# A change to a kernel

A Trainium2 kernel in raw Bass. Each change is traced through the code before it is run; then its result is given, and at the end why.

## The inputs

From the reference program:

~~~python
D_MODEL = 1024
BATCH = 1
SEQ = 512
DEPTH = 1
RET_HEADS = 8
RET_DK = 64
RET_DV = 128
RET_CHUNK = 128
DIFF_HEADS = 8
DIFF_DK = 64
DIFF_DV = 2 * DIFF_DK
Q_BLOCK = 128
EPS = 1e-6
RET_QK = RET_HEADS * RET_DK
RET_V = RET_HEADS * RET_DV
DIFF_QK = DIFF_HEADS * 2 * DIFF_DK
DIFF_V = DIFF_HEADS * DIFF_DV
IN_SPLITS = (RET_QK, RET_QK, RET_V, RET_V, DIFF_QK, DIFF_QK, DIFF_V, DIFF_V, D_MODEL, D_MODEL)
N_IN = 2 * RET_QK + 2 * RET_V + 2 * DIFF_QK + 2 * DIFF_V + 2 * D_MODEL
D_MIX = D_MODEL
A_HEAD_DIM = 64
A_HEADS = (D_MIX // 2) // A_HEAD_DIM
A_WIDTH = A_HEADS * A_HEAD_DIM
DILATED_PATTERNS = ((128, 1), (512, 4), (2048, 16))
BLOCK = 128
B_HEADS = 8
QK_NOPE_DIM = 64
QK_ROPE_DIM = 32
V_HEAD_DIM = (D_MIX - A_WIDTH) // B_HEADS
B_WIDTH = B_HEADS * V_HEAD_DIM
Q_LORA_RANK = 256
KV_LORA_RANK = 128
ROPE_THETA = 10000.0
REL_BUCKETS = 32
REL_MAX_DISTANCE = 2048
IN_COLS = sum(IN_SPLITS_2)
_drawn_inputs = setup_inputs
def setup_inputs(seed=0):
    out = dict(first_inputs(seed))
    for name, value in second_inputs(seed + 1).items():
        if name != "x":
            out[name + "_2"] = value
    return out
def setup_inputs(seed=0):
    import zlib
    import numpy as np
    out = dict(_drawn_inputs(seed))
    spreads = {}
    factors = {'norm_g': 3.206,
     'ret_norm_g': 8.0,
     'diff_q_norm_g': 8.0,
     'diff_k_norm_g': 8.0,
     'diff_lq1': 200.0,
     'diff_lk1': 53.648,
     'diff_lq2': 8.0,
     'diff_lk2': 8.0,
     'diff_sub_norm_g': 8.0,
     'rel_bias_2': 8.0,
     'norm_gain_2': 6.105,
     'a_q_gain_2': 8.0,
     'a_k_gain_2': 8.0,
     'q_c_gain_2': 8.0,
     'kv_c_gain_2': 8.0,
     'qn_gain_2': 8.0,
     'qr_gain_2': 8.0,
     'kn_gain_2': 8.0,
     'kr_gain_2': 8.0}
    for name, (base, spread) in spreads.items():
        noise = np.random.default_rng([zlib.crc32(name.encode()), seed]).standard_normal(out[name].shape)
        drawn = base * np.exp(spread * noise) if base else spread * noise
        out[name] = __import__('jax').numpy.asarray(drawn.astype(out[name].dtype))
    for name, factor in factors.items():
        out[name] = (out[name] * factor).astype(out[name].dtype)
    return out
~~~

## The kernel

This version passes the check below. Parts that the changes do not touch are left out, as marked.

~~~python
from contextlib import ExitStack
import numpy as np
import concourse.bass as bass
from concourse import mybir
F32 = mybir.dt.float32
F32R = mybir.dt.float32r
I32 = mybir.dt.int32
ALU = mybir.AluOpType
ACT = mybir.ActivationFunctionType
AX = mybir.AxisListType
P = 128
S = 512
D = 1024
# ... lines 14 to 17 left out
RH, RDK, RDV = 8, 64, 128
H, DK, DV = 8, 64, 128
N_IN = 9216
A_W = 512
QL, KVL, ROPE, NOPE = 256, 128, 32, 64
IN2 = 4 * A_W + QL + KVL + ROPE + A_W
LAM_INIT = 0.8 - 0.6
MLA_K = NOPE + ROPE
RAW_SLOTS, CHUNK = 2, 2
SPLIT_SLOTS = 4
NCOL = 44
# ... lines 29 to 55 left out
NG = len(GROUPS)
NK = [g[3] for g in GROUPS]
SLAB0 = [sum(NK[:i]) for i in range(NG)]
GROUP_OF = [g for g in range(NG) for _ in range(NK[g])]
CHUNKS = [(g, k, min(CHUNK, NK[g] - k)) for g in range(NG) for k in range(0, NK[g], CHUNK)]
CHUNK_OF = [c for c, (_, _, n) in enumerate(CHUNKS) for _ in range(n)]
CHUNK_START = [SLAB0[g] + k for g, k, _ in CHUNKS]
# ... lines 63 to 67 left out
G_QD, G_DIFF, G_DIFF0, G_DIFF1 = 10, 13, 13, 19
HEAD_NORM = {10: 0, 11: 1024, 14: 512, 15: 1536, 25: 0, 26: 512}
TURNED = {G_RET_OUT: 8, G_DIFF_OUT: 16}
TURN0 = {g: KD * i for i, g in enumerate(TURNED)}
# ... lines 72 to 86 stand in the diff
    n = s - RET_SLAB
    return divmod(n, 4) if 0 <= n < RET_STEPS else (None, None)
def in_diff(g):
    return G_DIFF0 <= g <= G_DIFF1
HEAD_STEPS = 3 * (4 * H + 2) + 1
HEADS_FIRST = 23
def heads_slot_of(g, k):
    return TT * (SLAB0[g] + k - SLAB0[G_VALUES])
# ... lines 95 to 156 left out
def build(nc, a):
    with ExitStack() as ctx:
        def sb(name, shape, dt, scope=ctx):
            return scope.enter_context(nc.sbuf_tensor(name, shape, dt))
        def sem(name):
            return ctx.enter_context(nc.semaphore(name))
        with ExitStack() as scope:
            ret_f = sb("ret_f", [P, 2, 2, S], F32, scope)
            st_f = sb("st_f", [P, 2, 3, P], F32, scope)
            kd_f = sb("kd_f", [P, 2, 3, P], F32, scope)
        x_sb = sb("x_sb", [P, TT, D], F32)
        hT_hi = sb("hT_hi", [P, KD, S], F32R)
        hT_lo = sb("hT_lo", [P, KD, S], F32R)
# ... lines 170 to 173 left out
        with ExitStack() as scope:
            z_sb = sb("z_sb", [P, TT, 3072], F32, scope)
        with ExitStack() as scope:
            oT_hi = sb("oT_hi", [P, KD, S], F32R, scope)
            oT_lo = sb("oT_lo", [P, KD, S], F32R, scope)
            sg_sb = sb("sg_sb", [P, KD, S], F32, scope)
        with ExitStack() as scope:
            sb("o_place", [P, 2 * KD, S], F32R, scope)
            m_hi = sb("m_hi", [P, KD // 2, S], F32R, scope)
            m_lo = sb("m_lo", [P, KD // 2, S], F32R, scope)
        with ExitStack() as scope:
            z_ret = sb("z_ret", [P, TT, 2048], F32, scope)
        sb("z_place", [P, TT, 3072], F32)
# ... lines 187 to 196 stand in the diff
            cT_hi = sb("cT_hi", [P, 3, S], F32R, scope)
            cT_lo = sb("cT_lo", [P, 3, S], F32R, scope)
            rms_row = sb("rms_row", [P, S], F32, scope)
        with ExitStack() as scope:
            prob = sb("prob", [P, 2, 2, S], F32, scope)
        sb("c_place", [P, 7, S], F32)
        pT = sb("pT", [P, 2, 2, S], F32)
        bias = sb("bias", [P, 3, S], F32)
        dist = sb("dist", [P, S], F32)
# ... lines 206 to 208 left out
        cols = sb("cols", [P, NCOL], F32)
        small = sb("small", [P, 36], F32)
        rope_g = sb("rope_g", [P, 2, ROPE], F32)
        lam_v = sb("lam_v", [P, 4, DK], F32)
# ... lines 213 to 236 left out
        rms_dram = nc.dram_tensor("rms_dram", [2, S], F32)
        Z = [ctx.enter_context(nc.psum_tensor(f"Z{i}", [P, 512], F32)) for i in range(4)]
        A = [ctx.enter_context(nc.psum_tensor(f"A{i}", [P, 512], F32)) for i in range(4)]
        kdec_c, qdec_c, chunk_c, freq_c = small[:, 0:8], small[:, 8:16], small[:, 16:20], small[:, 20:36]
        rms_ready, rms_out, rms_in_row = sem("rms_ready"), sem("rms_out"), sem("rms_in_row")
        mix_tanh, m_high, m_low = sem("mix_tanh"), sem("m_high"), sem("m_low")
        x2_high, x2_low, x2_square, x2_sum, x2_mm = (sem(n) for n in ("x2_high", "x2_low", "x2_square", "x2_sum", "x2_mm"))
        pair_out, pair_gated, pair_hi, pair_lo = sem("pair_out"), sem("pair_gated"), sem("pair_hi"), sem("pair_lo")
        h_turned, h_qk, h_mm, h_max, h_exp = sem("h_turned"), sem("h_qk"), sem("h_mm"), sem("h_max"), sem("h_exp")
        h_inv, h_pt, h_pt_out, h_o = sem("h_inv"), sem("h_pt"), sem("h_pt_out"), sem("h_o")
        row_spread, row_turned, row_evicted, pair_first = (sem(n) for n in ("row_spread", "row_turned", "row_evicted", "pair_first"))
        w_first, x_hi, x_lo = sem("w_first"), sem("x_hi"), sem("x_lo")
        x_loaded = [sem(f"x_loaded{t}") for t in range(TT)]
        xt_loaded = [sem(f"xt_loaded{i}") for i in range(5)]
        q_scaled = sem("q_scaled")
        g_loaded, c_loaded, d_loaded, warm = sem("g_loaded"), sem("c_loaded"), sem("d_loaded"), sem("warm")
        x_again, causal_in, row_out = sem("x_again"), sem("causal_in"), sem("row_out")
        dil_in = [sem(f"dil_in{i}") for i in range(4)]
        out_done = sem("out_done")
        raw_ready = [sem("raw_ready0"), sem("raw_ready1")]
        hi_ready, lo_ready, slab_used, z_ready = sem("hi_ready"), sem("lo_ready"), sem("slab_used"), sem("z_ready")
        z_by_act, z_by_dve, th_ready, th_used = sem("z_by_act"), sem("z_by_dve"), sem("th_ready"), sem("th_used")
        t_ready, t_hi, t_lo = sem("t_ready"), sem("t_hi"), sem("t_lo")
        sq_ready, sq_used, src_ready = sem("sq_ready"), sem("sq_used"), sem("src_ready")
        acc_ready = sem("acc_ready")
        cols_ready, lam_dots, lam_exps, lam_ready = sem("cols_ready"), sem("lam_dots"), sem("lam_exps"), sem("lam_ready")
        row_mm, row_ready, o_normed = sem("row_mm"), sem("row_ready"), sem("o_normed")
        gated, head_normed = sem("gated"), sem("head_normed")
# ... lines 265 to 271 stand in the diff
        p_t, p_out, o_mm, o_out = sem("p_t"), sem("p_out"), sem("o_mm"), sem("o_out")
        lat_square, lat_summed = sem("lat_square"), sem("lat_summed")
        trig_in, trig, latent = sem("trig_in"), sem("trig"), sem("latent")
        dve_chain, pool_chain = sem("dve_chain"), sem("pool_chain")
# ... lines 276 to 282 left out
        def slab_freed(eng, s):
            g = GROUP_OF[s]
            if s == SLAB0[g] + NK[g] - 1:
# ... lines 286 to 290 left out
            return sgd_sb if g > G_DIFF else sg_sb
        def block_of(g, t):
            return GROUPS[g][5] // P + t
        def mixed(k):
# ... lines 295 to 300 stand in the diff
        sin_k = lam_v[:, 0, :].rearrange("p (t f) -> p t f", t=TT)
        cos_k = lam_v[:, 1, :].rearrange("p (t f) -> p t f", t=TT)
        sin_q, cos_q = ([gateT[:, 2, 128 * j + 64 * i:128 * j + 64 * (i + 1)].rearrange("p (t f) -> p t f", t=TT)
                         for i in range(2)] for j in range(2))
        q4 = z_sb[:, :, Z_QLAT:Z_QLAT + 768].rearrange("p t (h e) -> p t h e", h=H)
        def turn_gain(g, k):
            return cols[:, TURNED[g] + k:TURNED[g] + k + 1]
# ... lines 308 to 314 left out
        def head_rows(p, j):
            return slice(DK * j, DK * (j + 1)) if p < H // 2 else slice(0, MLA_K)
# ... lines 317 to 332 left out
        def row_bank(p):
            return A[3] if p < H - 1 else A[0]
        def score_columns(i, shared):
            c0 = P if shared and i == 1 else 0
            return slice(c0, c0 + P * (i + 1))
        def head_bias(slot):
            return bias[:, slot, :] if slot < 3 else gateT[:, 7, :]
# ... lines 340 to 347 left out
        def _(sp):
            def chunk(c):
                g, k, n = CHUNKS[c]
                name, col, width = GROUPS[g][0:3]
                if c >= RAW_SLOTS:
                    sp.wait_ge(lo_ready, CHUNK_START[c - RAW_SLOTS] + CHUNKS[c - RAW_SLOTS][2])
                src = a[name][P * k:P * (k + n), col:col + width].rearrange("(s p) c -> p s c", p=P)
                sp.dma_start(raw[:, c % RAW_SLOTS, 0:n, 0:width], src).then_inc(raw_ready[c % RAW_SLOTS], 16)
            def x_turned(k, n):
                src = a["xT"][P * k:P * (k + n), :].rearrange("(s p) c -> p s c", p=P)
# ... lines 358 to 363 stand in the diff
            x_turned(1, 1)
            chunk(1)
            x_turned(2, 2)
# ... lines 367 to 370 left out
            for t in range(TT):
                sp.dma_start(x_sb[:, t, :], a["x"][0, P * t:P * (t + 1), :]).then_inc(x_loaded[t], 16)
            chunk(4)
            sp.dma_start(ident[:, :], a["c_ident"]).then_inc(c_loaded, 16)
            sp.dma_start(small[:, :], a["c_small"]).then_inc(c_loaded, 16)
            sp.dma_start(onehot, a["c_onehot"]).then_inc(d_loaded, 16)
            sp.dma_start(logc, a["c_logc"]).then_inc(d_loaded, 16)
            sp.dma_start(rel_b[:, :], a["rel_bias_2"]).then_inc(d_loaded, 16)
            sp.dma_start(decay[:, :, :], a["c_decay"].rearrange("p (h n) -> p h n", h=RH)).then_inc(d_loaded, 16)
            sp.dma_start(dist[:, :], a["c_alibi"]).then_inc(d_loaded, 16)
            sp.dma_start(rope_g[:, :, :], a["rope_gains"].to_broadcast([P, 2, ROPE])).then_inc(d_loaded, 16)
            sp.dma_start(lam_v[:, :, :], a["lam_vectors"].to_broadcast([P, 4, DK])).then_inc(d_loaded, 16)
            sp.dma_start(pos_i[:, :], a["positions"]).then_inc(d_loaded, 16)
            for c in range(5, len(CHUNKS)):
                g, k, n = CHUNKS[c]
                if g == G_LAM and k == 6:
# ... lines 387 to 392 stand in the diff
                    for i in range(TT):
                        src = a["xT"][2 * P * i:2 * P * (i + 1), :].rearrange("(s p) c -> p s c", p=P)
                        sp.dma_start(x2T[:, 2 * i:2 * i + 2, :], src).then_inc(x_again, 16)
                if g == G_LAYER2 and k == 0:
                    sp.wait_ge(bias_r, H)
                    sp.dma_start(dist[:, :], a["c_causal"]).then_inc(causal_in, 16)
                for p, at in enumerate(((G_LAYER2 + 1, 4), (G_LAYER2 + 1, 4), (G_GATES, 4), (G_GATES + 1, 0))):
                    if (g, k) == at:
                        if p < 2:
                            sp.wait_ge(s_max, 8 * H)
                            sp.wait_ge(x2_sum, 1)
                        else:
                            sp.wait_ge(h_max, 8 * (p - 1))
                        for j in range(2):
                            v = bias_dram[2 * p + j, 0:S]
                            shifted = bass.AP(tensor=v.tensor, offset=640 * (2 * p + j), ap=[[1, P], [1, S]])
                            slot = 2 * (p % 2) + j
                            sp.dma_start(head_bias(slot), shifted).then_inc(dil_in[slot], 16)
                chunk(c)
            for i in range(2):
                for t in range(TT):
                    sp.wait_ge(z_by_dve, dve_evacs[NG - 2 + i] + t + 1)
                    kb = block_of(NG - 2 + i, t)
                    sp.dma_start(a["out"][P * kb:P * (kb + 1), :], x2T[:, kb, :]).then_inc(out_done, 16)
            sp.wait_ge(out_done, 16 * 2 * TT)
        @block.scalar
        def _(act):
# ... lines 420 to 431 left out
            def take(g, t):
# ... lines 433 to 435 left out
                if kind == "queryT":
                    act.copy(qT[:, t, :], Z[t][:, :]).then_inc(z_by_act, 1)
                elif kind == "copy":
# ... lines 439 to 442 left out
                    elif NORMED_INPUT[g]:
                        layer = int(g >= G_LAYER2)
                        act.wait_ge(rms_ready, layer + 1)
                        act.activation((z_ret if g < G_RET else z_sb)[:, t, arg:arg + width], Z[t][:, 0:width], ACT.Copy,
                                       scale=rms[:, layer, 0, t:t + 1]).then_inc(z_by_act, 1)
# ... lines 448 to 451 left out
                elif kind == "gate_d":
# ... lines 453 to 458 left out
                    act.activation(tmp[:, t % 2, :], Z[t][:, :], ACT.Tanh,
                                   scale=rms[:, 0, 1, t:t + 1]).then_inc(gd_tanh, 1)
                elif kind in ("gate", "gateT"):
                    if kind == "gateT":
# ... lines 463 to 465 left out
                        act.activation(tmp[:, t % 2, :], gateT[:, arg // P + t, :], ACT.Tanh,
                                       scale=0.5).then_inc(th_ready, 1)
                    else:
                        if count["th"] >= TT:
                            act.wait_ge(th_used, count["th"] - TT + 1)
                        act.activation(gate_th[:, t, :], Z[t][:, :], ACT.Tanh,
                                       scale=rms[:, 0, 1, t:t + 1]).then_inc(th_ready, 1)
                    count["th"] += 1
            def turned(dst, gain):
                act.wait_ge(t_ready, count["t"] + 1)
                act.activation(dst, A[count["t"] % 4][:, :], ACT.Copy, scale=gain).then_inc(t_hi, 1)
                count["t"] += 1
            def x_high(k):
                act.wait_ge(xt_loaded[XT_DMA[k]], 16)
                act.activation(hT_hi[:, k, :], xT[:, k, :], ACT.Copy, scale=cols_in[:, k:k + 1]).then_inc(x_hi, 1)
# ... lines 481 to 489 left out
            def rms_read(layer):
                act.wait_ge(rms_out, 16 * (layer + 1))
                row = rms_dram[layer:layer + 1, :]
                act.dma_start(rms_row[:, :], row.to_broadcast([P, S])).then_inc(rms_in_row, 16)
            def mix_row(g, t):
                act.wait_ge(z_by_dve, dve_evacs[g] + t + 1)
                th = tanh_of(g)[:, block_of(g, t), :]
                act.activation(th, th, ACT.Tanh, scale=0.5).then_inc(mix_tanh, 1)
            def mixed_high(k):
                act.wait_ge(gated, k + 1)
                act.activation(mixed(k)[0], mT[:, k, :], ACT.Copy, scale=0.5).then_inc(m_high, 1)
            def input_high(k):
                g, t = G_OUT + k // TT, k % TT
                act.wait_ge(z_by_dve, dve_evacs[g] + t + 1)
                act.activation(hT_hi[:, k, :], x2T[:, k, :], ACT.Copy, scale=cols[:, 24 + k:25 + k]).then_inc(x2_high, 1)
# ... lines 505 to 508 left out
            def compressed_squares(t):
# ... lines 510 to 512 left out
                for i, (c0, c1) in enumerate(((0, 256), (256, 384), (384, 416))):
                    act.activation(scratch[:, c0:c1], z_sb[:, t, Z_CQ + c0:Z_CQ + c1], ACT.Square,
                                   accum_out=acc[:, 8 + 4 * i + t:9 + 4 * i + t]).then_inc(acc_ready, 1)
            def latent_square(q):
# ... lines 517 to 519 left out
                elif q == 0:
# ... lines 521 to 526 left out
                else:
                    t, half = divmod(i, 2)
                    src = z_sb[:, t, Z_QLAT + 384 * half:Z_QLAT + 384 * (half + 1)]
                    dst = tmp[:, q % 2, 0:384]
                act.activation(dst, src, ACT.Square).then_inc(lat_square, 1)
            def retention(s):
                r, step = ret_step_of(s)
                if step == 0 and r < RH // 2:
                    act.wait_ge(r_t, r + 1)
                    act.activation(kT[:, r % 2, :], A[2][:, :], ACT.Copy, scale=RDK ** -0.5).then_inc(r_turned, 1)
                if step == 2 and r:
                    act.wait_ge(c_loaded, 32)
                    for hh in range(2):
                        h = 2 * (r - 1) + hh
                        act.wait_ge(r_i, h + 1)
                        act.activation(o_sb[:, :, RDV * h:RDV * (h + 1)],
# ... lines 543 to 555 stand in the diff
                    h, i = divmod(n, 4)
                    if n < N:
                        for j in range(2):
                            act.wait_ge(s_max, 2 * n + j + 1)
                            p = diff_probs(j, n, P * (i + 1))
# ... lines 561 to 568 stand in the diff
                        act.wait_ge(o_mm, 4 * hd + 4)
                        for t in range(TT):
                            c = 32 + H * t + hd
                            act.activation(prob[:, 1, 0, P * t:P * (t + 1)], A[3][:, DV * t:DV * (t + 1)], ACT.Square,
                                           accum_out=stat[:, c:c + 1]).then_inc(o_squared, 1)
                    yield
            def heads_turned(p, c):
                K, slot = (P, head_slot(p, 0)) if p < H // 2 else (MLA_K, head_slot(p, c // 2))
                gain = cols[0:K, 37 + c:38 + c] if p < H // 2 else cols[0:K, 39 + c % 2:40 + c % 2]
                bank = A[3] if turn_number(p, c) == 1 else A[2]
                act.wait_ge(h_turned, turn_number(p, c) + 1)
                act.activation((kT if c % 2 else qT)[0:K, slot, :], bank[0:K, :], ACT.Copy, scale=gain).then_inc(h_qk, 1)
            def heads():
# ... lines 582 to 598 left out
                def exps(n, j):
                    w = P * (n % 4 + 1)
                    act.wait_ge(h_max, 2 * n + j + 1)
                    act.activation(probs[:, n % 4, j, 0:w], probs[:, n % 4, j, 0:w], ACT.Exp, bias=nmax[:, j, n:n + 1],
                                   scale=-1.0, accum_out=rsum[:, n, j:j + 1]).then_inc(h_exp, 1)
# ... lines 604 to 655 left out
            act.dma_start(cols_in[:, :], a["cols"]).then_inc(g_loaded, 16)
# ... lines 657 to 737 left out
        def _(pool):
# ... lines 739 to 744 left out
            def lo(s):
# ... lines 746 to 748 left out
                pool.tensor_tensor(w_lo[:, s % SPLIT_SLOTS, 0:width],
                                   raw[:, c % RAW_SLOTS, s - CHUNK_START[c], 0:width],
                                   w_hi[:, s % SPLIT_SLOTS, 0:width], ALU.subtract).then_inc(lo_ready, 1)
# ... lines 752 to 783 left out
            def latent_queries(step):
# ... lines 785 to 788 left out
                half = ROPE // 2
                t1, t2 = rope[:, :, :, 0:half], rope[:, :, :, half:ROPE]
                a1, a2 = (gateT[:, i, :].rearrange("p (t h f) -> p t h f", t=TT, h=H) for i in range(2))
                (sin1, sin2), (cos1, cos2) = ([v.unsqueeze(2).broadcast_to([P, TT, H, half]) for v in vs]
# ... lines 793 to 801 left out
                out, x, y, op = ((a1, t1, sin1, ALU.mult), (a2, t2, sin2, ALU.mult), (t1, t1, cos1, ALU.mult),
                                 (t2, t2, cos2, ALU.mult), (t1, t1, a2, ALU.subtract), (t2, t2, a1, ALU.add))[step - 2 * TT]
# ... lines 804 to 808 left out
            def diff_bias(h):
# ... lines 810 to 813 left out
                pool.tensor_scalar(bias[:, h % 2, :], dist[:, :], 2.0 ** -h, 0.5, ALU.mult,
                                   ALU.mult).then_inc(bias_r, 1)
            def diff():
                N = 4 * H
                for n in range(N + 4):
                    h, i = divmod(n, 4)
                    if 1 <= n < N + 1:
                        m = n - 1
                        pool.wait_ge(s_inv, m + 1)
# ... lines 823 to 829 stand in the diff
                    yield
            def heads():
                N = 4 * H
                def gate(n):
# ... lines 834 to 843 left out
                def low(n):
                    if n in SPLIT_STEP:
# ... lines 846 to 848 left out
                        pool.tensor_tensor(lo_, o_raw(p), hi_, ALU.subtract).then_inc(pair_lo, 1)
# ... lines 850 to 859 left out
            def heads_slot(g, k, steps):
                v = heads_slot_of(g, k)
                lo(SLAB0[g] + k + 3)
# ... lines 863 to 867 left out
            def diff_slot(g, k, steps):
                v = TT * (KD * (g - G_DIFF0) + k)
                lo(SLAB0[g] + k + 3)
                if g == G_DIFF0 and k == 1:
                    diff_bias(0)
                for half in range(2):
                    if normed_in(g) and k < 2:
                        c0, t = HEAD_NORM[g - 1], 2 * k + half
                        pool.wait_ge(z_by_act, act_evacs[g - 1] + t + 1)
                        square(z_sb[:, t, c0:c0 + 512], 512, squares_d)
                    for _ in range(diff_due(v + 2 * half + 1) - diff_due(v + 2 * half - 1)):
# ... lines 879 to 902 left out
        def _(dve):
# ... lines 904 to 937 left out
            def turned(dst_lo, dst_hi, gain):
                dve.wait_ge(t_hi, count["t"] + 1)
                dve.scalar_tensor_tensor(dst_lo, A[count["t"] % 4][:, :], gain, dst_hi,
                                         ALU.mult, ALU.subtract).then_inc(t_lo, 1)
                count["t"] += 1
            def x_low(k):
                dve.wait_ge(x_hi, k + 1)
                dve.scalar_tensor_tensor(hT_lo[:, k, :], xT[:, k, :], cols_in[:, k:k + 1], hT_hi[:, k, :],
                                         ALU.mult, ALU.subtract).then_inc(x_lo, 1)
            def row_rms(layer):
                if layer:
                    dve.wait_ge(x2_mm, 1)
                    sums, scale = A[3][:, 0:TT], 2.0 / D
                else:
                    dve.wait_ge(acc_ready, TT)
                    sums, scale = acc[:, 0:TT], 1.0 / D
# ... lines 954 to 957 left out
            def queries_scaled():
                dve.wait_ge(z_by_act, act_evacs[1])
                dve.wait_ge(rms_in_row, 16)
                for p in range(RH // 2):
                    dve.tensor_tensor(qT[:, p, :], qT[:, p, :], rms_row[:, :], ALU.mult).then_inc(q_scaled, 1)
            def mixed_low(k):
                dve.wait_ge(m_high, k + 1)
                hi_, lo_ = mixed(k)
                dve.scalar_tensor_tensor(lo_, mT[:, k, :], 0.5, hi_, ALU.mult, ALU.subtract).then_inc(m_low, 1)
            def input_low(k):
                dve.wait_ge(x2_high, k + 1)
                dve.scalar_tensor_tensor(hT_lo[:, k, :], x2T[:, k, :], cols[:, 24 + k:25 + k], hT_hi[:, k, :],
                                         ALU.mult, ALU.subtract).then_inc(x2_low, 1)
# ... lines 971 to 1136 left out
            def diff():
                N = 4 * H
                for n in range(N + 4):
# ... lines 1140 to 1143 left out
                    if n < N:
                        w = P * (i + 1)
                        if i == 0:
                            dve.wait_ge(bias_r, h + 1)
                        if n >= 4:
                            dve.wait_ge(p_t, n - 3)
                        for j in range(2):
                            dve.wait_ge(s_mm, 2 * max(n, n // 4 * 4 + 1) + j + 1)
                            dve.tensor_tensor_reduce(diff_probs(j, n, w), A[j][:, score_columns(i, True)],
                                                     bias[:, h % 2, S - w:S], -1.0, TOP, ALU.add, ALU.min,
                                                     nmax[:, j, n:n + 1]).then_inc(s_max, 1)
                    if 0 <= n - LAG < N:
# ... lines 1156 to 1160 left out
                        dve.tensor_copy(pT[:, 0, m % 2, 0:wm], A[2][:, 0:wm]).then_inc(p_out, 1)
                    if i == 3 and n >= 7:
                        hd = h - 1
                        dve.wait_ge(o_squared, TT * (hd + 1))
                        if hd % (H // 2) == 0:
                            dve.wait_ge(z_by_dve, dve_evacs[(G_DIFF0 + 4 if hd else G_DIFF0) + 1])
                        o = o_sb[:, :, DV * hd:DV * (hd + 1)]
                        dve.tensor_tensor(o, A[3][:, :].rearrange("p (t e) -> p t e", t=TT), o,
                                          ALU.mult).then_inc(o_out, 1)
                    if 1 <= n < N + 1:
                        m = n - 1
                        wm = P * (m % 4 + 1)
                        dve.wait_ge(s_scaled, m + 1)
                        p0 = diff_probs(0, m, wm)
# ... lines 1175 to 1185 stand in the diff
                    for _ in range(diff_due(v + t) - diff_due(v + t - 1)):
                        next(steps)
                    if normed_in(g) and k in (3, 4):
                        next(norms[g])
                    if g == G_DIFF0 + 4 and k in (5, 6):
# ... lines 1191 to 1197 left out
            def heads():
                N = 4 * H
                def scores(n, j):
                    p, i = divmod(n, 4)
                    w = P * (i + 1)
                    slot = 2 * (p % 2) + j
                    if i == 0 and p < H // 2:
                        dve.wait_ge(dil_in[slot], 16 * (p // 2 + 1))
                    if n == 4 * (H // 2) and j == 0:
                        dve.wait_ge(causal_in, 16)
                    b = head_bias(slot)[:, w - 1::-1] if p < H // 2 else dist[:, S - w:S]
# ... lines 1209 to 1211 left out
                    dve.tensor_tensor_reduce(probs[:, n % 4, j, 0:w], A[j][:, score_columns(i, p < H // 2)], b, -1.0, TOP,
                                             ALU.add, ALU.min, nmax[:, j, n:n + 1]).then_inc(h_max, 1)
                def turned_probs(m, j):
# ... lines 1215 to 1219 left out
                    dve.tensor_copy(turned_place(m, j),
                                    A[2][:, 0:P * (i + 1)].rearrange("p (b s) -> p b s", s=P)).then_inc(h_pt_out, 1)
                def pair_end(p):
# ... lines 1223 to 1225 left out
                    dve.scalar_tensor_tensor(o_raw(p), A[3][:, :], 0.5, o_raw(p), ALU.mult, ALU.mult).then_inc(pair_out, 1)
# ... lines 1227 to 1265 left out
            def rotate(view, heads, cos, sin, scr):
                half = ROPE // 2
# ... lines 1268 to 1413 left out
        def _(pe):
# ... lines 1415 to 1427 left out
            def retention(s):
# ... lines 1429 to 1439 left out
                if step == 1:
                    if r < RH // 2:
# ... lines 1442 to 1447 left out
                        for c in range(TT):
                            cc = slice(P * c, P * (c + 1))
                            for hh in range(2):
                                rows = slice(RDK * hh, RDK * (hh + 1))
                                last = pe.matmul(A[hh][:, cc], kT[rows, r % 2, cc], qT[rows, r, cc],
# ... lines 1453 to 1455 left out
                    if r:
# ... lines 1457 to 1459 left out
                        for c in range(1, TT):
                            cc = slice(P * c, P * (c + 1))
                            for hh in range(2):
                                rows = slice(RDK * hh, RDK * (hh + 1))
                                pe.matmul(A[2 + hh][:, cc], qT[rows, p, cc], st_f[rows, p % 2, c - 1, :],
                                          start=c == 1, stop=False, skip_group_check=True)
                if step == 2 and r:
                    pe.wait_ge(z_by_act, act_evacs[3 + p // 2])
                    for hh in range(2):
                        pe.wait_ge(r_pf, 2 * p + hh + 1)
                        for c in range(TT):
                            cc = slice(P * c, P * (c + 1))
                            v0 = 1024 + 256 * p + P * hh
                            last = pe.matmul(A[2 + hh][:, cc], ret_f[:, p % 2, hh, cc], z_ret[:, c, v0:v0 + P],
                                             start=False, stop=c == TT - 1, skip_group_check=True)
                        last.then_inc(r_i, 1)
                if step == 3 and r < RH // 2:
# ... lines 1477 to 1480 left out
                    for c in range(3):
                        for hh in range(2):
                            v0 = 1024 + 256 * r + P * hh
                            last = pe.matmul(A[3][RDK * hh:RDK * (hh + 1), P * c:P * (c + 1)],
                                             kd_f[:, r % 2, c, RDK * hh:RDK * (hh + 1)], z_ret[:, c, v0:v0 + P],
                                             start=True, stop=True)
# ... lines 1487 to 1494 stand in the diff
                    last = pe.transpose(diff_qk_bank(w, i)[:, P * t:P * (t + 1)], z_sb[:, t, c0:c0 + P], ident[:, :])
                last.then_inc(qk_t, 1)
            def diff():
# ... lines 1498 to 1511 stand in the diff
                    if im == 0 and hm:
                        pe.wait_ge(o_out, hm)
                    if im == 0 and hm % (H // 2) == 0:
                        pe.wait_ge(z_by_act, act_evacs[G_DIFF0 + 4 if hm else G_DIFF0])
                    for kb in range(im + 1):
                        kk = slice(P * kb, P * (kb + 1))
                        last = pe.matmul(A[3][:, DV * im:DV * (im + 1)], pT[:, 0, m % 2, kk], diff_values(hm)[:, kb, :],
                                         start=kb == 0, stop=kb == im)
                    last.then_inc(o_mm, 1)
                def turn_probs(m):
                    pe.wait_ge(s_comb, m + 1)
# ... lines 1523 to 1530 stand in the diff
                    last.then_inc(p_t, 1)
                pe.wait_ge(lam_ready, 1)
                scores(0)
                for n in range(N + 4):
                    h, i = divmod(n, 4)
                    if 0 <= n - LAG < N:
                        turn_probs(n - LAG)
# ... lines 1538 to 1545 stand in the diff
                    if 0 <= n - 3 < N and i == 3:
                        outputs(n - 3)
                    yield
            last_turn = []
            def heads_turn(p, c):
# ... lines 1551 to 1557 left out
                K = P if p < H // 2 else MLA_K
                bank = A[3] if turn_number(p, c) == 1 else A[2]
                for t in range(TT):
                    last = pe.transpose(bank[0:K, P * t:P * (t + 1)], src[:, t, :], ident[:, :])
                last.then_inc(h_turned, 1)
                last_turn.append((h_qk, turn_number(p, c) + 1))
            def heads():
                N = 4 * H
                def scores(n, js):
# ... lines 1567 to 1571 left out
                    for i in (0, 1) if shared and n % 4 == 0 else (n % 4,):
                        for j in js:
                            rows, slot = head_rows(p, j), head_slot(p, j)
                            pe.matmul(A[j][:, score_columns(i, shared)], qT[rows, slot, P * i:P * (i + 1)],
                                      kT[rows, slot, 0:P * (i + 1)], start=True, stop=True).then_inc(h_mm, 1)
                def turn_probs(m, j):
# ... lines 1578 to 1580 left out
                    for kb in range(m % 4 + 1):
                        kk = slice(P * kb, P * (kb + 1))
                        last = pe.transpose(A[2][:, kk], probs[:, m % 4, j, kk], ident[:, :])
                    last.then_inc(h_pt, 1)
                    last_turn.append((h_pt_out, 2 * m + j + 1))
                def turn_row(p):
# ... lines 1587 to 1589 left out
                    elif p:
                        pe.wait_ge(pair_out, p)
                    for i in range(4):
                        cc = slice(P * i, P * (i + 1))
# ... lines 1594 to 1638 left out
            def turn_when_ready(g, k):
                half = k // 4
                if k % 4 == 0:
                    if g == G_RET_OUT:
                        pe.wait_ge(r_xe, RH)
                        pe.wait_ge(th_used, 4 * (half + 1))
                    else:
                        pe.wait_ge(o_normed, 4 * (half + 3))
# ... lines 1647 to 1746 left out
def kernel(**inputs):
# ... lines 1748 to 1754 left out
    cols = np.concatenate([
# ... lines 1756 to 1775 left out
~~~

## The check

Each version is built for the chip and then run in the instruction-level simulator with its race detector on. The run must end, and the outputs must be finite and agree with the reference within bounds. A version can fail by a data race, a semaphore race, a deadlock, NaN or inf, wrong values, a read of memory that it has not written, or a refusal by the build. The simulator fills memory that was never written with NaN and refuses most reads of bytes that still belong to an earlier tile.

## Change 1, to the kernel above

~~~diff
--- before.py
+++ after.py
@@ -72,15 +72,20 @@
 TURN_LAT = KD * len(TURNED)
 XT_DMA = [0, 1, 2, 2, 3, 3, 4, 4]
 WARM = 4
-DIFF_FIRST, DIFF_SECOND, DIFF_THIRD, DIFF_LAST = 10, 116, 160, 208
+DIFF_FIRST, DIFF_SECOND, DIFF_THIRD, DIFF_LAST = 16, 116, 130, 208
 def diff_due(v):
     if v < DIFF_FIRST:
         return 0
     if v < DIFF_SECOND:
-        return 36 * (v - DIFF_FIRST + 1) // (DIFF_SECOND - DIFF_FIRST)
+        return 34 * (v - DIFF_FIRST + 1) // (DIFF_SECOND - DIFF_FIRST)
     if v < DIFF_THIRD:
-        return 36 + 22 * (v - DIFF_SECOND + 1) // (DIFF_THIRD - DIFF_SECOND)
-    return min(86, 58 + 28 * (v - DIFF_THIRD + 1) // (DIFF_LAST - DIFF_THIRD))
+        return 34 + 5 * (v - DIFF_SECOND + 1) // (DIFF_THIRD - DIFF_SECOND)
+    return min(86, 39 + 47 * (v - DIFF_THIRD + 1) // (DIFF_LAST - DIFF_THIRD))
+def keys_first(w):
+    return w % 4 != 0
+def turn_count(w, i):
+    return 2 * w + 1 + (1 - i if keys_first(w) else i)
+KEYS_SPREAD = {8: 0, 12: 1, 20: 2, 28: 3, 36: 4, 40: 5, 44: 6, 48: 7}
 RET_SLAB = SLAB0[G_RET0]
 RET_STEPS = 4 * (RH // 2 + 1)
 def ret_step_of(s):
@@ -187,10 +192,16 @@
         with ExitStack() as scope:
             decay = sb("decay", [P, RH, P], F32, scope)
         m_sb = sb("m_sb", [P, TT, D], F32)
+        with ExitStack() as scope:
+            keys_once = sb("keys_once", [P, 2, S], F32R, scope)
+            sb("sgd_middle", [P, 2, S], F32, scope)
+            q_stack = sb("q_stack", [P, 4, S], F32R, scope)
         sgd_sb = sb("sgd_sb", [P, KD, S], F32)
         xT = sgd_sb[:, :, :]
         mT, x2T, gateT = (v[:, :, :].rearrange("p t d -> p (t d)").rearrange("p (k s) -> p k s", k=KD)
                           for v in (m_sb, x_sb, o_sb))
+        with ExitStack() as scope:
+            k_stack = sb("k_stack", [P, 4, 2, S], F32R, scope)
         qT = sb("qT", [P, 4, S], F32)
         kT = sb("kT", [P, 4, S], F32)
         with ExitStack() as scope:
@@ -265,7 +276,8 @@
         r_t, r_turned, r_s, r_u, r_i = (sem(n) for n in ("r_t", "r_turned", "r_s", "r_u", "r_i"))
         r_kf, r_pf, r_sf = sem("r_kf"), sem("r_pf"), sem("r_sf")
         r_xe, q_latent = sem("r_xe"), sem("q_latent")
-        qk_t, qk_out, bias_r = sem("qk_t"), sem("qk_out"), sem("bias_r")
+        qk_t, bias_r = sem("qk_t"), sem("bias_r")
+        q_hi, q_lo, k_hi, k_lo, k_in = sem("q_hi"), sem("q_lo"), sem("k_hi"), sem("k_lo"), sem("k_in")
         s_mm, s_max, s_exp, s_comb = sem("s_mm"), sem("s_max"), sem("s_exp"), sem("s_comb")
         s_inv, s_scaled = sem("s_inv"), sem("s_scaled")
         gd_tanh, o_squared = sem("gd_tanh"), sem("o_squared")
@@ -295,6 +307,9 @@
             return (m_hi[:, k, :], m_lo[:, k, :]) if k < KD // 2 else (oT_hi[:, k - KD // 2, :], oT_lo[:, k - KD // 2, :])
         def diff_qk_bank(w, i):
             return A[2] if w else A[2 + i]
+        def stack_slot(w, j):
+            return 2 * (w % 2) + j
+        halves = (slice(0, DK), slice(DK, P))
         def diff_probs(j, n, w):
             return x_sb[:, n % 4, 512 * j:512 * j + w]
         LATENT_SQUARES = [("q", i) for i in range(2 * TT)] + [("k", t) for t in range(TT)]
@@ -358,6 +373,13 @@
                 sp.dma_start(xT[:, k:k + n, :], src).then_inc(xt_loaded[XT_DMA[k]], 16)
             def first_slab(k):
                 sp.dma_start(raw[:, 0, k, :], a["w_in"][P * k:P * (k + 1), 0:512]).then_inc(raw_ready[0] if k else w_first, 16)
+            def keys_spread(w):
+                sp.wait_ge(k_lo, w + 1)
+                if w >= 2:
+                    sp.wait_ge(s_mm, 8 * (w - 1))
+                for j in range(2):
+                    for half in halves:
+                        sp.dma_start(k_stack[half, stack_slot(w, j), :, :].bitcast(F32), keys_once[halves[j], :, :].bitcast(F32)).then_inc(k_in, 16)
             x_turned(0, 1)
             first_slab(0)
             first_slab(1)
@@ -387,6 +409,8 @@
                     sp.wait_ge(row_ready, 1)
                     sp.dma_start(bias_dram[:, :], bias_row).then_inc(row_out, 16)
                     sp.wait_ge(row_out, 16)
+                if SLAB0[g] + k - SLAB0[G_DIFF0] in KEYS_SPREAD:
+                    keys_spread(KEYS_SPREAD[SLAB0[g] + k - SLAB0[G_DIFF0]])
                 if g == G_DIFF_OUT + 1 and k == 0:
                     sp.wait_ge(p_t, 4 * H)
                     sp.wait_ge(s_comb, 4 * H)
@@ -543,13 +567,18 @@
                                        A[2 + hh][:, :].rearrange("p (t e) -> p t e", t=TT), ACT.Copy,
                                        scale=qdec_c[:, h:h + 1]).then_inc(r_xe, 1)
             def diff_queries(w):
-                act.wait_ge(qk_t, 2 * w + 1)
-                act.activation(qT[:, w % 2, :], diff_qk_bank(w, 0)[:, :], ACT.Copy,
-                               scale=cols[:, 35:36]).then_inc(qk_out, 1)
+                act.wait_ge(qk_t, turn_count(w, 0))
+                if w >= 2:
+                    act.wait_ge(s_mm, 8 * (w - 1))
+                for j, half in enumerate(halves):
+                    act.activation(q_stack[half, stack_slot(w, j), :], diff_qk_bank(w, 0)[half, :], ACT.Copy,
+                                   scale=cols[half, 35:36]).then_inc(q_hi, 1)
             def diff_keys(w):
-                act.wait_ge(qk_t, 2 * w + 2)
-                act.activation(kT[:, w % 2, :], diff_qk_bank(w, 1)[:, :], ACT.Copy,
-                               scale=cols[:, 36:37]).then_inc(qk_out, 1)
+                act.wait_ge(qk_t, turn_count(w, 1))
+                if w:
+                    act.wait_ge(k_in, 64 * w)
+                act.activation(keys_once[:, 0, :], diff_qk_bank(w, 1)[:, :], ACT.Copy,
+                               scale=cols[:, 36:37]).then_inc(k_hi, 1)
             def diff():
                 N = 4 * H
                 for n in range(N + 4):
@@ -561,8 +590,8 @@
                             act.activation(p, p, ACT.Exp, bias=nmax[:, j, n:n + 1], scale=-1.0,
                                            accum_out=rsum[:, n, j:j + 1]).then_inc(s_exp, 1)
                     yield
-                    if i in (1, 2) and h + 1 < H:
-                        (diff_queries if i == 1 else diff_keys)(h + 1)
+                    if i in (0, 1) and h + 1 < H:
+                        (diff_keys if keys_first(h + 1) == (i == 0) else diff_queries)(h + 1)
                         yield
                     if i == 2 and n >= 6:
                         hd = (n - 6) // 4
@@ -823,7 +852,7 @@
                         p1 = diff_probs(1, m, P * (m % 4 + 1))
                         pool.tensor_scalar(p1, p1, rinv[:, m, 1:2], lam[:, 0:1], ALU.mult, ALU.mult).then_inc(s_scaled, 1)
                     yield
-                    if i in (1, 2) and h + 1 < H:
+                    if i in (0, 1) and h + 1 < H:
                         yield
                     if i == 2 and h + 1 < H:
                         diff_bias(h + 1)
@@ -1175,11 +1204,26 @@
                         dve.scalar_tensor_tensor(p0, p0, rinv[:, m, 0:1], diff_probs(1, m, wm), ALU.mult,
                                                  ALU.add).then_inc(s_comb, 1)
                     yield
-                    if i in (1, 2) and h + 1 < H:
+                    if i in (0, 1) and h + 1 < H:
                         yield
-                    yield
+                        (keys_low if keys_first(h + 1) == (i == 0) else queries_low)(h + 1)
+                    yield
+            def queries_low(w):
+                for j, half in enumerate(halves):
+                    dve.wait_ge(q_hi, 2 * w + j + 1)
+                    slot = stack_slot(w, j)
+                    dve.scalar_tensor_tensor(q_stack[halves[1 - j], slot, :], diff_qk_bank(w, 0)[half, :],
+                                             cols[half, 35:36], q_stack[half, slot, :], ALU.mult,
+                                             ALU.subtract).then_inc(q_lo, 1)
+            def keys_low(w):
+                dve.wait_ge(k_hi, w + 1)
+                dve.scalar_tensor_tensor(keys_once[:, 1, :], diff_qk_bank(w, 1)[:, :], cols[:, 36:37], keys_once[:, 0, :],
+                                         ALU.mult, ALU.subtract).then_inc(k_lo, 1)
             def diff_slot(g, k, steps, norms):
                 v = TT * (KD * (g - G_DIFF0) + k)
+                if g == G_DIFF0 and k == 1:
+                    queries_low(0)
+                    keys_low(0)
                 for t in range(TT):
                     if normed_in(g) and 2 <= TT * k + t <= 8 and t % 2 == 0:
                         head_sums(2 * k + t // 2 - 1, squares_d)
@@ -1487,8 +1531,9 @@
                     last.then_inc(r_u, 1)
             def diff_turn(w, i):
                 c0 = 1024 * i + P * w
-                if 4 * w - 4 + i > 0:
-                    pe.wait_ge(p_out, 4 * w - 4 + i)
+                at = turn_count(w, i) - turn_count(w, 0 if w % 4 == 0 else 1)
+                if 4 * w - 5 + at > 0:
+                    pe.wait_ge(p_out, 4 * w - 5 + at)
                 if w == H // 2:
                     pe.wait_ge(head_normed, 12 + 4 * i)
                 for t in range(TT):
@@ -1498,14 +1543,18 @@
                 N = 4 * H
                 def scores(n):
                     h = n // 4
-                    pe.wait_ge(qk_out, 2 * h + 2)
+                    if n % 4 == 0:
+                        pe.wait_ge(q_lo, 2 * h + 2)
+                        pe.wait_ge(k_in, 64 * (h + 1))
                     if n:
                         pe.wait_ge(s_max, 2 * n)
                     for i in (0, 1) if n % 4 == 0 else (n % 4,):
                         for j in range(2):
-                            rows = slice(DK * j, DK * (j + 1))
-                            pe.matmul(A[j][:, score_columns(i, True)], qT[rows, h % 2, P * i:P * (i + 1)],
-                                      kT[rows, h % 2, 0:P * (i + 1)], start=True, stop=True).then_inc(s_mm, 1)
+                            bank, keys = A[j][:, score_columns(i, True)], slice(0, P * (i + 1))
+                            slot = stack_slot(h, j)
+                            q = q_stack[:, slot, P * i:P * (i + 1)]
+                            pe.matmul(bank, q, k_stack[:, slot, 0, keys], start=True, stop=False)
+                            pe.matmul(bank, q, k_stack[:, slot, 1, keys], start=False, stop=True).then_inc(s_mm, 1)
                 def outputs(m):
                     hm, im = divmod(m, 4)
                     pe.wait_ge(p_out, m + 1)
@@ -1523,8 +1572,11 @@
                     if m:
                         pe.wait_ge(p_out, m)
                     job, mi = divmod(m + 1, 4)
-                    if mi in (1, 2) and job + 1 < H:
-                        pe.wait_ge(qk_out, 2 * job + 2 + mi)
+                    if mi in (0, 1) and 0 < job + 1 < H:
+                        if keys_first(job + 1) == (mi == 0):
+                            pe.wait_ge(k_lo, job + 2)
+                        else:
+                            pe.wait_ge(q_lo, 2 * job + 4)
                     for kb in range(m % 4 + 1):
                         kk = slice(P * kb, P * (kb + 1))
                         last = pe.transpose(A[2][:, kk], diff_probs(0, m, S)[:, kk], ident[:, :])
@@ -1538,8 +1590,8 @@
                     if 0 <= n - 3 < N and i != 3:
                         outputs(n - 3)
                     yield
-                    if i in (1, 2) and h + 1 < H:
-                        diff_turn(h + 1, i - 1)
+                    if i in (0, 1) and h + 1 < H:
+                        diff_turn(h + 1, 1 - i if keys_first(h + 1) else i)
                         yield
                     if n + 1 < N and i != 0:
                         scores(n + 1)
~~~

### Trace

1. The hunks in order.
- `diff_due` is re-paced. `turn_count` and `keys_first` are added, and `KEYS_SPREAD` maps slab offsets to heads.
- `keys_once` (2 rows of S), `sgd_middle` (2) and `q_stack` (4) are laid over `sgd_sb` (8 rows). `k_stack` (4x2 rows) is laid over `qT` plus `kT` (4+4 rows).
- `qk_out` is replaced by `q_hi`, `q_lo`, `k_hi`, `k_lo` and `k_in`.
- `stack_slot` and `halves` are added.
- SP gains `keys_spread`, four DMAs per head, and a call to it before certain chunks.
- ACT's `diff_queries` and `diff_keys` write high parts. The turns move from i = 1, 2 to i = 0, 1 in all generators.
- DVE gains `queries_low` and `keys_low`.
- PE: `diff_turn` has a new `p_out` threshold, `scores` has new operands, and `turn_probs` has new waits on A[2].

2. Arithmetic of the stacks. For j, `q_stack[half, slot]` holds q_hi on half j, and `queries_low` puts q_lo on `halves[1 - j]`. Both halves of `k_stack` slot j hold `keys_once[halves[j]]`. The matmul with index 0 gives (q_hi + q_lo)·k_hi, and index 1 adds the same with k_lo. `start=True, stop=False` then `start=False, stop=True` form one group on the same columns. The values are right.

3. Legality. In `queries_low` the PSUM input, the scalar and the SBUF input all start on the same half; only the output starts on the other. One tensor input is in PSUM. The `bitcast(F32)` on both sides keeps the SP DMA free of a cast, which the Trainium skill allows only from GpSimd. Both overlays are exactly as large as the buffers beneath them (8 rows each), so no space is added.

4. Is `k_in` a sound count? Head w adds 4 x 16 = 64. Spread w+1 waits `k_lo` >= w+2, and that needs ACT's `diff_keys(w + 1)`, which waits `k_in` >= 64(w+1). So only one batch is in flight, and 64(h+1) in `scores` means that all four copies landed.

5. Slot reuse. Scores for i = 1 are issued with i = 0, so each head gives 4 + 2 + 2 = 8 increments of `s_mm`. The wait 8(w-1) covers heads 0 to w-2, and slot w%2 was last used by w-2. Both `keys_spread` and `diff_queries` carry it.

6. Can SP's new waits starve the weight stream? Pool runs `lo(SLAB0[g] + k + 3)` first in a slot, so a spread before offset s needs its `k_lo` by slab s-4. Each of heads 0 to 6 takes 10 steps; DVE's `keys_low` sits at step 10(w-1)+3, or +6 for w = 4.
- w = 1: step 3, 34·9//100 = 3, v = 24, slab 6; the limit is 8.
- w = 4: step 36, 34 + 5·6//14 = 36, v = 121, slab 30; the limit is 32.
- w = 5: step 43, v = 136, slab 34; the limit is 36.
- w = 7: step 63, 39 + 47·40//78 = 63, v = 169, slab 42; the limit is 44.

No cycle appears here. `scores(28)` at step 70 falls at v = 181, slab 45, and SP reaches the spread at 48 by then.

7. Which bank do the turns use? `diff_qk_bank(w, i)` returns `A[2]` for every w > 0, keys and queries alike. Keys and queries of one head therefore follow each other through one bank. The first must be read by ACT and DVE before PE writes the second.

8. What orders this in the middle? Take w = 2, n = 4: `diff_turn(2, 1)` writes the keys. At n = 5 PE first runs `turn_probs(n - LAG)`. `LAG` is not printed. The old threshold `4 * w - 4 + i` at n = 4(w-1)+1+i equals n-1, which fits LAG = 2. So m = 3, `divmod(4, 4)` = (1, 0), `keys_first(2)` is true, and PE waits `k_lo` >= 3. That is `keys_low(2)`. The turn of the queries then waits `p_out` >= 4·2-5+1 = 4. Closed for this head.

9. The first trip, w = 1. At n = 0 `scores(0)` has already waited `q_lo` >= 2, so A[2] is free of head 0's queries. `keys_first(1)` is true and i = 0, so `diff_turn(1, 1)` puts the keys in A[2], with at = 0 and 4·1-5+0 = -1: no wait. `scores(n + 1)` is skipped since i = 0.

10. Then n = 1. `turn_probs(1 - LAG)` has m = -1 for LAG = 2 and is not called; LAG = 3 does not call it either. LAG = 1 would make `turn_probs(0)` wait `q_lo` >= 4 before the turn that feeds it, a deadlock, and does not fit the old threshold. `outputs(-2)` is not called. `diff_turn(1, 0)` has at = turn_count(1,0) - turn_count(1,1) = 4 - 3 = 1, so 4·1-5+1 = 0 and `if 4 * w - 5 + at > 0` is false. `w == H // 2` is false. The transposes write all of A[2] with no wait on `k_hi` or `k_lo`.

11. Was this closed before the change? The old turns of head 1 came at n = 1 and n = 2. Before the second, `turn_probs(0)` ran with mi = 1 and waited `qk_out` >= 3, the first evacuation. Moving both turns one n earlier puts the first pair before any `turn_probs`, so that guard has no instruction to sit on.

12. Does another wait between the two turns order them? PE's turns are steps 2 and 5: v = 21 and v = 30, slabs 5 and 7 of group 13. No group boundary lies between, so no Z evacuation wait is due. `scores(2)` with its `s_max` wait follows the second turn. Weights of slab 7 were lowered in Pool's slot 4, v <= 19, before DVE's `keys_low(1)` at v = 24. PE's slot body is left out, but its printed weight waits point at earlier work.

13. Consequence: PE's write of A[2] for head 1's queries has no order against ACT's read for `keys_once[:, 0, :]` and DVE's read in `keys_low(1)`. The Trainium skill says that engines are independent and that TensorE writing a bank while VectorE or ScalarE reads the same quadrant is a collision. About two slabs of matmuls usually separate them in time, but that is no order.

14. Overlay ends, briefly. `keys_once` is last read by spread 7, and `scores(28)` waits for it; DVE's `s_mm` wait at n = 28 carries that on. The gate groups' targets in `sgd_sb` are not printed.

15. Weighing: the values, counts and slot reuse hold, and SP has room. The unguarded rewrite of A[2] at n = 1 is missing its order on every schedule and comes early in the differential heads. The forecast is that the race detector reports it; a hidden PE wait in the slot body is the main way for it to pass.

Verdict before the run: it fails with a data race (chance of passing: 9 in 100).

### Result

The version failed with a data race.

~~~text
PsumBankConflict: PSUM bank conflict (core 0): PE WRITE(A2) and the earlier Activation READ(A2) both use PSUM bank 6, partitions 0-31, and nothing orders them: the earlier instruction is Activation instruction #201 and engine PE is only synchronized with Activation instructions through #197.
Prior Instruction I-983 : ACT Activation wait:S[k_in]>=64 out=[dt.float32r@keys_once_set:[[1024, 128], [1, 512]]] in=[dt.float32@A2_set:[[512, 128], [1, 512]], 0, dt.float32@cols_set+36:[[44, 128], [1, 1]], 0] func=ActivationFunctionType.Copy  update:S[k_hi]++1
Current Instruction I-6644 :  PE Matmult out=[dt.float32@A2_set:[[512, 128], [1, 128]]] in=[dt.float32@ident_set:[[128, 128], [1, 128]], dt.float32@z_sb_set+128:[[12288, 128], [1, 128]]] start_tensor_calc=True stop_tensor_calc=True is_transpose=True tile_size=(128, 128) tile_position=(0, 0) 
~~~

## Trying a fix

Step 10 found this fault. `Activation instruction #201`, with `k_in>=64`, is `diff_keys(1)` reading `A2`; I-6644, the PE transpose at `z_sb_set+128`, is `diff_turn(1, 0)`. PE needs `k_lo` >= 2 there, which covers ACT's read and DVE's. Later heads have that wait in `turn_probs`.

~~~diff
--- before.py
+++ after.py
@@ -1535,4 +1535,6 @@
                 if 4 * w - 5 + at > 0:
                     pe.wait_ge(p_out, 4 * w - 5 + at)
+                if w == 1 and at:
+                    pe.wait_ge(k_lo, 2)
                 if w == H // 2:
                     pe.wait_ge(head_normed, 12 + 4 * i)
~~~

`keys_low(1)` raises `k_lo` to 2 after both reads of A[2]. DVE issues it at step 3 (v = 24), before PE's step 5 (v = 30), and it needs only PE's step 2 and spread 0, so no cycle appears. Turns of heads 2 to 7 recount as guarded. The remaining risk is a hidden second fault: the gate groups' writes over `sgd_sb`, or the later use of `qT` and `kT` over `k_stack`, stand in left-out lines. Chance of passing: 80 in 100.

The patched version passed the check.

The run confirms that `k_lo` >= 2 before head 1's second turn closes the reported fault and that no deadlock or second fault follows; it was not on a chip. The patch cures and keeps the change, giving up only PE's freedom to overtake those reads. The forecast's "needs only PE's step 2 and spread 0" is false: ACT reaches `diff_keys(1)` after the `exp` waits on `s_max`, and DVE waits `bias_r`. Those come earlier.

## Why change 1 failed

Two engines on one PSUM bank and quadrant need an order, by the message and the Trainium skill's PSUM page. Before the change, `turn_probs(0)` ran between head 1's two turns and its `qk_out` wait gave that order. A chip is exposed too: overlapping accesses raise a collision error, and an early write would replace keys not yet read (not run).

The trace in hindsight. The forecast was right. Step 10 decided it: for head 1's second turn, `if 4 * w - 5 + at > 0` compares 0 with 0, and no other wait before the write covers the reads. The message confirms the ACT pair of step 13; it does not name the DVE pair, which stays likely.

A side remark in step 12 is false. It says that PE's "printed weight waits point at earlier work", but no PE wait on `hi_ready` or `lo_ready` is printed. The result settles that doubt: nothing left out ordered the pair.

Steps 8, 10 and 11 rest on an inferred LAG. Recounted numbers hold: the thresholds -1, 0 and 4, turns at v = 21 and v = 30, and 8 `s_mm` increments per head. The patched version shows no second fault.

To carry over. When a change moves writes of a shared PSUM bank earlier in a software pipeline, evaluate each conditional wait for the first trip and check that the old guard, or another wait that covers the same reads, still stands before the second write.
